# A change to a kernel

A Trainium2 kernel in Tile. Each change is traced through the code before it is run; then its result is given, and at the end why.

## The inputs

From the reference program:

~~~python
D_MODEL = 1024
BATCH = 1
SEQ = 2048
DEPTH = 1
DEC_BATCH = 1
DEC_SEQ = 64
PAST_LEN = 512
CHUNK = 64
D_PLE = 256
D_A = 1024
CONV_W = 3
H_B = 8
K_B = 128
V_B = 128
D_B = H_B * V_B
SPLIT_SIZES = (D_A, D_A, D_A, D_A, H_B * K_B, H_B * K_B, D_B, D_B, D_MODEL, D_MODEL)
N_IN = 4 * D_A + 2 * H_B * K_B + 2 * D_B + 2 * D_MODEL
EPS = 1e-6
QK_SCALE = K_B ** -0.5
kernel_name = 'hybrid_shortconv_hgrn2_stream_step'
_drawn_inputs = setup_inputs
def setup_inputs(seed: int = 0) -> dict:
    key = jax.random.key(seed)
    ks = jax.random.split(key, 20)
    nrm = jax.random.normal
    f32 = jnp.float32
    return {
        'x_prompt': nrm(ks[0], (BATCH, SEQ, D_MODEL), f32),
        'x_sample': nrm(ks[1], (DEC_BATCH, DEC_SEQ, D_MODEL), f32),
        'state_conv': nrm(ks[2], (DEPTH, DEC_BATCH, CONV_W - 1, D_A), f32),
        'state_hgrn': 0.5 * nrm(ks[3], (DEPTH, DEC_BATCH, H_B, K_B, V_B), f32),
        'p_prompt': nrm(ks[4], (DEPTH, BATCH, SEQ, D_PLE), f32),
        'p_sample': nrm(ks[5], (DEPTH, DEC_BATCH, DEC_SEQ, D_PLE), f32),
        'w_in': nrm(ks[6], (DEPTH, D_MODEL, N_IN), f32) * D_MODEL ** -0.5,
        'conv_w': nrm(ks[7], (DEPTH, CONV_W, D_A), f32) * CONV_W ** -0.5,
        'lb_raw': 0.1 * nrm(ks[8], (DEPTH + 1, H_B * K_B), f32),
        'g_pre': 1.0 + 0.05 * nrm(ks[9], (DEPTH, D_MODEL), f32),
        'g_onorm': 1.0 + 0.05 * nrm(ks[10], (DEPTH, D_B), f32),
        'w_a_out': nrm(ks[11], (DEPTH, D_A, D_MODEL), f32) * D_A ** -0.5,
        'w_b_out': nrm(ks[12], (DEPTH, D_B, D_MODEL), f32) * D_B ** -0.5,
        'w_o': nrm(ks[13], (DEPTH, D_MODEL, D_MODEL), f32) * D_MODEL ** -0.5,
        'g_post': 1.0 + 0.05 * nrm(ks[14], (DEPTH, D_MODEL), f32),
        'g_ple': 1.0 + 0.05 * nrm(ks[15], (DEPTH, D_MODEL), f32),
        'w_ple_gate': nrm(ks[16], (DEPTH, D_MODEL, D_MODEL), f32) * D_MODEL ** -0.5,
        'w_ple_proj': nrm(ks[17], (DEPTH, D_PLE, D_MODEL), f32) * D_PLE ** -0.5,
    }
def setup_inputs(seed=0):
    import zlib
    import numpy as np
    out = dict(_drawn_inputs(seed))
    spreads = {}
    factors = {'g_ple': 8.0}
    for name, (base, spread) in spreads.items():
        noise = np.random.default_rng([zlib.crc32(name.encode()), seed]).standard_normal(out[name].shape)
        drawn = base * np.exp(spread * noise) if base else spread * noise
        out[name] = __import__('jax').numpy.asarray(drawn.astype(out[name].dtype))
    for name, factor in factors.items():
        out[name] = (out[name] * factor).astype(out[name].dtype)
    return out
~~~

## The kernel

This version passes the check below. Lines that stand in the diff are not repeated here, as marked.

~~~python
# ... lines 1 to 4 stand in the diff
from concourse.masks import make_identity
from concourse._compat import with_exitstack
F32 = mybir.dt.float32
F32R = mybir.dt.float32r
I32 = mybir.dt.int32
AF = mybir.ActivationFunctionType
ALU = mybir.AluOpType
PSUM = bass.MemoryType.PSUM
P = 128
D = 1024
KB = D // P
NH = 8
CH = 64
SEQ = 2048
DEC = 64
TOK = SEQ + DEC
PLE = 256
EPS = 1e-6
QK_SCALE = 128 ** -0.5
VA, BA, CA, ZA, QQ, FF, IV, ZB, GA, GB = range(10)
W_A, W_B, W_O, W_G = 80, 88, 96, 104
# ... lines 26 to 53 stand in the diff
def hybrid_step(
    ctx: ExitStack,
    tc: tile.TileContext,
    x_tok: bass.AP,
    x_fm: bass.AP,
    p_fm: bass.AP,
    w_blk: bass.AP,
    w_ple: bass.AP,
    vecs: bass.AP,
    hist0: bass.AP,
    s0: bass.AP,
    y_fm: bass.AP,
    conv_p: bass.AP,
    conv_s: bass.AP,
    hgrn_p: bass.AP,
    hgrn_s: bass.AP,
):
# ... lines 71 to 83 stand in the diff
    uid = [0]
    def nm(s):
# ... lines 86 to 92 stand in the diff
    ident = const.tile([P, P], F32, tag="ident", name="ident")
    make_identity(nc, ident)
    ones = const.tile([P, 1], F32, tag="ones", name="ones")
    V.memset(ones, 1.0)
    mhalf = const.tile([P, 1], F32, tag="mhalf", name="mhalf")
    V.memset(mhalf, -0.5)
    caus = const.tile([P, P], I32, tag="caus", name="caus")
    tri = rt(P)
# ... lines 101 to 107 stand in the diff
    for i in range(2):
        t = const.tile([P, NT, P], F32, tag=f"att{i}", name=f"att{i}")
        V.memset(t, 0.0)
        atts.append(t)
    vec = const.tile([P, 9, KB], F32, tag="vec", name="vec")
    G.dma_start(vec, vecs)
    g_pre, g_on, g_post, g_ple = (vec[:, i, :] for i in range(4))
    cw = [vec[:, 4 + i, :] for i in range(3)]
    lb0, lb1 = vec[:, 7, :], vec[:, 8, :]
    lbt = const.tile([P, 4, KB], F32, tag="lbt", name="lbt")
    lb, omlb, nomlb = lbt[:, 0, :], lbt[:, 1, :], lbt[:, 2, :]
    tmp = lbt[:, 3, :]
    V.tensor_tensor(tmp, lb0, lb1, ALU.max)
    V.tensor_tensor(lb, lb0, tmp, ALU.subtract)
    V.tensor_tensor(omlb, lb1, tmp, ALU.subtract)
    A.activation(lb, lb, AF.Exp)
    A.activation(omlb, omlb, AF.Exp)
    V.tensor_tensor(tmp, lb, omlb, ALU.add)
    V.reciprocal(tmp, tmp)
    V.tensor_tensor(lb, lb, tmp, ALU.mult)
    V.tensor_scalar(omlb, lb, -1.0, 1.0, ALU.mult, ALU.add)
    V.tensor_scalar(nomlb, lb, 1.0, -1.0, ALU.mult, ALU.add)
    hist_p = const.tile([P, KB, 2], F32, tag="histp", name="hist_p")
# ... lines 131 to 137 stand in the diff
        else:
            V.tensor_copy(hi, src)
        (V if lo_eng == "dve" else G).tensor_tensor(lo, src, hi.bitcast(F32), ALU.subtract)
    def big_tile(slot):
        return big.tile([P, 2, KB, TB], F32R, tag=slot, name=nm(slot))
    def load_w(idx):
        parts = []
        for hf in range(2):
            raw = wp.tile([P, 4, P], F32, tag="raw", name=nm("raw"), bufs=3)
            SP.dma_start(raw, w_blk[idx, hf])
            hi = wp.tile([P, 4, P], F32R, tag="hi", name=nm("hi"))
            lo = wp.tile([P, 4, P], F32R, tag="lo", name=nm("lo"))
            with tc.high_priority():
# ... lines 151 to 157 stand in the diff
        hi, lo = w[k // 4]
        whi, wlo = hi[:, k % 4, :], lo[:, k % 4, :]
        T.matmul(ps, whi, act[:, 0, k, c], start=k == 0, stop=False)
        T.matmul(ps, whi, act[:, 1, k, c], start=False, stop=False)
        last[0] = T.matmul(ps, wlo, act[:, 0, k, c], start=False, stop=k == KB - 1).ins
    def gemm_ps(s):
        return psg.tile([P, 512], F32, tag="pg", name=nm("pg"))[:, : s["n"]]
    def cols_of(s):
        return slice(s["off"], s["off"] + s["n"])
    def gemm(idx, act, segs):
        w = load_w(idx)
        outs = []
        for s in segs:
            ps = gemm_ps(s)
# ... lines 172 to 177 stand in the diff
        pss = [gemm_ps(s) for _ in idxs]
        for ps, w in zip(pss, ws):
            for k in range(KB - 1):
                mm3(ps, w, act, k, cols_of(s))
        with placed():
            for ps, w in zip(pss, ws):
                mm3(ps, w, act, KB - 1, cols_of(s))
        return pss
    def tiles_of(n):
        return [(i, i * P, min(P, n - i * P)) for i in range((n + P - 1) // P)]
    def rstd_of(ms_ap, out_ap, scale):
        V.tensor_scalar(out_ap, ms_ap, scale, EPS, ALU.mult, ALU.add)
        shape = [out_ap.shape[0], out_ap.shape[1]]
        G.tensor_tensor(out_ap, out_ap, mhalf[: shape[0], :].to_broadcast(shape), ALU.pow)
    def spread(cols, n):
        pb = ps_attn()
        with placed():
            for i, o, ln in tiles_of(n):
                T.matmul(
                    pb[:, o : o + ln], cols[:ln, i : i + 1].to_broadcast([ln, P]), ident[:ln, :ln], start=True, stop=True
                )
        r = rt(n)
        A.copy(r, pb[:, :n])
        return r
    def col_rstd(acc, n):
        pc = ps_attn()
        cols = small.tile([P, NT], F32, tag="cols", name=nm("cols"))
        with placed():
            for i, o, ln in tiles_of(n):
                T.matmul(pc[:ln, i : i + 1], acc[:, o : o + ln], ones, start=True, stop=True)
        nf = n // P
        if nf:
            rstd_of(pc[:, :nf], cols[:, :nf], 1.0 / D)
# ... lines 211 to 216 stand in the diff
            cols = small.tile([P, NT], F32, tag="cols", name=nm("cols"))
# ... lines 218 to 224 stand in the diff
                rstd_of(sc[:ln, 0:1], cols[:ln, i : i + 1], 1.0 / D)
            s["cols"] = cols
        yield
        for s in segs:
            n = s["n"]
# ... lines 230 to 503 stand in the diff
            evac(1, pss[1:])
            j0 = 2
# ... lines 506 to 526 stand in the diff
        rs = spread(cols, n)
        for j in range(KB):
# ... lines 529 to 566 stand in the diff
            yield
    def run(gen, n=None):
        got = None
        for i, got in enumerate(gen):
            if n is not None and i + 1 == n:
                break
# ... lines 573 to 635 stand in the diff
    import numpy as np
    import concourse.bacc as bacc
    from concourse.bass_utils import run_bass_kernel_spmd
    i = {k: np.asarray(v) for k, v in inputs.items()}
# ... lines 640 to 647 stand in the diff
    vecs = np.stack(rows).reshape(9, KB, P).transpose(2, 0, 1)
    arrays = dict(
        x_tok=x,
        x_fm=x.T,
        p_fm=p.T,
        w_blk=w,
        w_ple=blocked(i["w_ple_proj"][0]),
        vecs=vecs,
        hist0=i["state_conv"][0, 0].reshape(2, KB, P).transpose(2, 1, 0),
        s0=i["state_hgrn"][0, 0],
    )
    arrays = {k: np.ascontiguousarray(v) for k, v in arrays.items()}
    outs = dict(y_fm=(D, TOK), conv_p=(P, KB, 2), conv_s=(P, KB, 2), hgrn_p=(NH, P, P), hgrn_s=(NH, P, P))
    nc = bacc.Bacc("TRN2", target_bir_lowering=False, num_devices=1)
    args = {k: nc.dram_tensor(k, a.shape, mybir.dt.from_np(a.dtype), kind="ExternalInput").ap() for k, a in arrays.items()}
    args |= {k: nc.dram_tensor(k, s, F32, kind="ExternalOutput").ap() for k, s in outs.items()}
    with tile.TileContext(nc) as tc:
        hybrid_step(tc, **args)
    r = run_bass_kernel_spmd(nc, [arrays], core_ids=[0]).results[0]
# ... lines 667 to 670 stand in the diff
~~~

## The check

Each version is built for the chip and then run in the instruction-level simulator with its race detector on. The run must end, and the outputs must be finite and agree with the reference within bounds. A version can fail by a data race, a semaphore race, a deadlock, NaN or inf, wrong values, a read of memory that it has not written, or a refusal by the build. The simulator fills memory that was never written with NaN and refuses most reads of bytes that still belong to an earlier tile. Tile gives a tile its slot at its first write; tiles of one tag take their slots in the order in which the code first writes them, while other ready work may be reordered; a deadlock over slots is found when the kernel is built.

## Change 1, to the kernel above

~~~diff
--- before.py
+++ after.py
@@ -1,4 +1,5 @@
 from contextlib import ExitStack, nullcontext
+from functools import partial
 import concourse.bass as bass
 import concourse.tile as tile
 from concourse import mybir
@@ -26,28 +27,29 @@
 LEAD = (1, 1, 5, 1)
 REST = 3
 PRE = 5
-TAIL = (1, 1, 3, 1)
-BLOCKS = [[512], [512], [512], [320, 256]]
+RING = 13
+XB = 3
+TAIL = (1, 1, 4, 1)
+TAIL2 = (1, 1, 3, 1)
+CUT = 512
+BLOCKS = [[288, 288], [512], [512], [512]]
 def plan():
     out, t0 = [], 0
     for sizes in BLOCKS:
-        segs, off = [], 0
-        for n in sizes:
-            g, runs, o = [], [], 0
-            n_p = max(0, min(n, SEQ - t0))
-            while o < n_p:
-                ln = min(2 * CH, n_p - o)
-                g.append(dict(off=o, len=ln, sample=False, first=t0 + o == 0))
-                o += ln
-            if n_p:
-                runs.append((0, n_p, False))
-            if n > n_p:
-                g.append(dict(off=n_p, len=n - n_p, sample=True, first=False))
-                runs.append((n_p, n - n_p, True))
-            segs.append(dict(t0=t0, off=off, n=n, groups=g, runs=runs, last=t0 <= SEQ - 1 < t0 + n))
-            t0 += n
-            off += n
-        out.append(segs)
+        n = sum(sizes)
+        segs = [dict(t0=t0 + sum(sizes[:i]), off=sum(sizes[:i]), n=w) for i, w in enumerate(sizes)]
+        runs, groups = [], []
+        for lo, hi, sample in ((0, CUT, False), (CUT, CUT + DEC, True), (CUT + DEC, TOK, False)):
+            a, b = max(lo, t0) - t0, min(hi, t0 + n) - t0
+            if a < b:
+                runs.append((a, b - a, sample))
+                for o in range(a, b, 2 * CH):
+                    groups.append(dict(off=o, len=min(2 * CH, b - o), sample=sample, first=t0 + o == 0))
+        npair = sum(g["len"] == 2 * CH for g in groups)
+        assert all(g["len"] == 2 * CH for g in groups[:npair])
+        parts = [groups[i : i + 4] for i in range(0, npair, 4)] + [[g] for g in groups[npair:]]
+        out.append(dict(t0=t0, n=n, segs=segs, runs=runs, npair=npair, parts=parts, groups=groups, last=t0 + n == TOK))
+        t0 += n
     assert t0 == TOK
     return out
 @with_exitstack
@@ -71,13 +73,12 @@
     nc = tc.nc
     V, A, G, T, SP = nc.vector, nc.scalar, nc.gpsimd, nc.tensor, nc.sync
     blocks = plan()
-    TB = max(sum(s["n"] for s in b) for b in blocks)
-    NS = max(s["n"] for b in blocks for s in b)
-    NT = (NS + P - 1) // P
+    TB = max(b["n"] for b in blocks)
+    NT = 4
     const = ctx.enter_context(tc.tile_pool(name="const", bufs=1))
     big = ctx.enter_context(tc.tile_pool(name="big", bufs=1))
     wp = ctx.enter_context(tc.tile_pool(name="wp", bufs=4))
-    ring = ctx.enter_context(tc.tile_pool(name="ring", bufs=18))
+    ring = ctx.enter_context(tc.tile_pool(name="ring", bufs=RING))
     small = ctx.enter_context(tc.tile_pool(name="small", bufs=4))
     psg = ctx.enter_context(tc.tile_pool(name="psg", bufs=5, space=PSUM))
     psa = ctx.enter_context(tc.tile_pool(name="psa", bufs=3, space=PSUM))
@@ -86,7 +87,7 @@
         uid[0] += 1
         return f"{s}_{uid[0]}"
     def rt(n=None):
-        t = ring.tile([P, NS + 4], F32, tag="r", name=nm("r"))
+        t = ring.tile([P, TB + 4], F32, tag="r", name=nm("r"))
         return t if n is None else t[:, :n]
     def ps_attn():
         return psa.tile([P, 512], F32, tag="pa", name=nm("pa"))
@@ -101,7 +102,7 @@
     G.memset(tri, 1.0)
     G.affine_select(out=tri, in_=tri, pattern=[[1, P]], compare_op=ALU.is_ge, fill=0.0, base=0, channel_multiplier=-1)
     V.tensor_copy(caus, tri)
-    keep = const.tile([P, NS], F32, tag="keep", name="keep")
+    keep = const.tile([P, TB], F32, tag="keep", name="keep")
     V.memset(keep, 1.0)
     V.memset(keep.rearrange("p (c t) -> p c t", t=CH)[:, :, 0:1], 0.0)
     atts = []
@@ -131,7 +132,7 @@
     V.memset(hist_p, 0.0)
     hist_s = const.tile([P, KB, 2], F32, tag="hists", name="hist_s")
     G.dma_start(hist_s, hist0)
-    state = const.tile([P, NH, P], F32, tag="state", name="state")
+    states = [None] * NH
     def split(src, hi, lo, hi_eng="act", lo_eng="dve"):
         if hi_eng == "act":
             A.copy(hi, src)
@@ -151,7 +152,7 @@
                 split(raw, hi, lo)
             parts.append((hi, lo))
         return parts
-    last = [None]
+    last, hooks = [None], []
     def placed():
         return tc.issue_after(last[0]) if last[0] is not None else nullcontext()
     def mm3(ps, w, act, k, c):
@@ -172,6 +173,8 @@
             for k in range(KB):
                 mm3(ps, w, act, k, cols_of(s))
             outs.append(ps)
+            if hooks:
+                hooks.pop(0)()
         return outs
     def gemm_late(idxs, act, s):
         ws = [load_w(i) for i in idxs]
@@ -211,6 +214,10 @@
         if n % P:
             rstd_of(pc[: n % P, nf : nf + 1], cols[: n % P, nf : nf + 1], 1.0 / D)
         return cols
+    def load_x(s, k):
+        t = ring.tile([P, 512], F32, tag="x", name=nm("x"), bufs=XB)[:, : s["n"]]
+        SP.dma_start(t, x_fm[k * P : (k + 1) * P, s["t0"] : s["t0"] + s["n"]])
+        return t
     def prenorm(segs, h):
         for s in segs:
             n = s["n"]
@@ -218,7 +225,7 @@
             for i, o, ln in tiles_of(n):
                 sc = small.tile([P, 2], F32, tag="ss2", name=nm("ss2"))
                 for hf in range(2):
-                    xt = wp.tile([P, 512], F32, tag="raw", name=nm("xt"), bufs=3)
+                    xt = rt(512)
                     SP.dma_start(xt[:ln], x_tok[s["t0"] + o : s["t0"] + o + ln, hf * 512 : hf * 512 + 512])
                     A.activation(xt[:ln], xt[:ln], AF.Square, accum_out=sc[:ln, hf : hf + 1])
                 V.tensor_tensor(sc[:ln, 0:1], sc[:ln, 0:1], sc[:ln, 1:2], ALU.add)
@@ -230,274 +237,229 @@
             rs = spread(s["cols"], n)
             c = slice(s["off"], s["off"] + n)
             for k in range(KB):
-                xk = rt(n)
-                SP.dma_start(xk, x_fm[k * P : (k + 1) * P, s["t0"] : s["t0"] + n])
+                xk = load_x(s, k)
                 V.scalar_tensor_tensor(xk, xk, g_pre[:, k : k + 1], rs, ALU.mult, ALU.mult)
                 split(xk, h[:, 0, k, c], h[:, 1, k, c])
                 yield
-    def path_a(segs, h, a, js):
-        for j in js:
-            p_c = gemm(CA * 8 + j, h, segs)
-            cs = []
-            for s, ps in zip(segs, p_c):
-                t = rt(s["n"])
-                A.copy(t, ps)
-                cs.append(t)
+    def path_a(bl, h, a):
+        segs, n = bl["segs"], bl["n"]
+        for j in range(KB):
+            ct = rt(n)
+            for s, ps in zip(segs, gemm(CA * 8 + j, h, segs)):
+                A.copy(ct[:, cols_of(s)], ps)
             yield
-            p_v = gemm(VA * 8 + j, h, segs)
-            cv = []
-            for s, ps, ct in zip(segs, p_v, cs):
-                u = rt()
-                pos = 0
-                conv = rt(s["n"])
-                for o, ln, smp in s["runs"]:
-                    hist = hist_s if smp else hist_p
-                    G.tensor_copy(u[:, pos : pos + 2], hist[:, j, :])
-                    V.tensor_tensor(u[:, pos + 2 : pos + 2 + ln], ps[:, o : o + ln], ct[:, o : o + ln], ALU.mult)
-                    G.tensor_copy(hist[:, j, :], u[:, pos + ln : pos + ln + 2])
-                    d = conv[:, o : o + ln]
-                    V.tensor_scalar(d, u[:, pos : pos + ln], cw[0][:, j : j + 1], None, ALU.mult)
-                    for w in (1, 2):
-                        V.scalar_tensor_tensor(d, u[:, pos + w : pos + w + ln], cw[w][:, j : j + 1], d, ALU.mult, ALU.add)
-                    pos += ln + 2
-                cv.append(conv)
+            u, conv = rt(), rt(n)
+            pos = [r[0] + 2 * i for i, r in enumerate(bl["runs"])]
+            hists = [hist_s if r[2] else hist_p for r in bl["runs"]]
+            for q, hist in zip(pos, hists):
+                G.tensor_copy(u[:, q : q + 2], hist[:, j, :])
+            for s, ps in zip(segs, gemm(VA * 8 + j, h, segs)):
+                for (o, ln, _), q in zip(bl["runs"], pos):
+                    lo, hi = max(o, s["off"]), min(o + ln, s["off"] + s["n"])
+                    if lo < hi:
+                        V.tensor_tensor(
+                            u[:, q + 2 + lo - o : q + 2 + hi - o], ps[:, lo - s["off"] : hi - s["off"]], ct[:, lo:hi], ALU.mult
+                        )
+            for (o, ln, _), q, hist in zip(bl["runs"], pos, hists):
+                d = conv[:, o : o + ln]
+                A.mul(d, u[:, q : q + ln], cw[0][:, j : j + 1])
+                for w in (1, 2):
+                    V.scalar_tensor_tensor(d, u[:, q + w : q + w + ln], cw[w][:, j : j + 1], d, ALU.mult, ALU.add)
+                G.tensor_copy(hist[:, j, :], u[:, q + ln : q + ln + 2])
             yield
-            p_z = gemm(ZA * 8 + j, h, segs)
-            zs = []
-            for s, ps in zip(segs, p_z):
-                t = rt(s["n"])
-                A.activation(t, ps, AF.Sigmoid)
-                V.tensor_tensor(t, ps, t, ALU.mult)
-                zs.append(t)
+            z = rt(n)
+            for s, ps in zip(segs, gemm(ZA * 8 + j, h, segs)):
+                A.activation(z[:, cols_of(s)], ps, AF.Sigmoid)
+                V.tensor_tensor(z[:, cols_of(s)], ps, z[:, cols_of(s)], ALU.mult)
             yield
-            p_b = gemm(BA * 8 + j, h, segs)
-            for s, ps, z, conv in zip(segs, p_b, zs, cv):
-                c = slice(s["off"], s["off"] + s["n"])
-                V.tensor_tensor(z, ps, z, ALU.mult)
-                V.tensor_tensor(conv, z, conv, ALU.mult)
-                split(conv, a[:, 0, j, c], a[:, 1, j, c])
+            for s, ps in zip(segs, gemm(BA * 8 + j, h, segs)):
+                V.tensor_tensor(z[:, cols_of(s)], ps, z[:, cols_of(s)], ALU.mult)
+            V.tensor_tensor(conv, z, conv, ALU.mult)
+            split(conv, a[:, 0, j, :n], a[:, 1, j, :n])
             yield
-    def gates(segs, h, idx):
-        sg = []
-        for s, ps in zip(segs, gemm(idx, h, segs)):
-            t = rt(s["n"])
+    def gates(bl, h, idx):
+        t = rt(bl["n"])
+        for s, ps in zip(bl["segs"], gemm(idx, h, bl["segs"])):
+            A.activation(t[:, cols_of(s)], ps, AF.Sigmoid)
+        return t
+    def chunks(t):
+        return t.rearrange("p (c t) -> p c t", t=CH)
+    def head_prep(bl, h, hd):
+        segs, n, npair = bl["segs"], bl["n"], bl["npair"]
+        nch, np1, np3 = n // CH, npair * P, npair * 3 * CH
+        sf, lg, b, eq = rt(n), rt(n), rt(n), rt(n)
+        for s, ps in zip(segs, gemm(FF * 8 + hd, h, segs)):
+            A.activation(sf[:, cols_of(s)], ps, AF.Sigmoid)
+        A.activation(lg, sf, AF.Ln, bias=lb[:, hd : hd + 1], scale=omlb[:, hd : hd + 1])
+        V.tensor_scalar(sf, sf, nomlb[:, hd : hd + 1], omlb[:, hd : hd + 1], ALU.mult, ALU.add)
+        V.tensor_tensor_scan(b, keep[:, :n], lg, 0.0, ALU.mult, ALU.add)
+        ref = chunks(b)[:, :, CH // 2 - 1 : CH // 2]
+        V.tensor_tensor(chunks(lg), chunks(b), ref.to_broadcast([P, nch, CH]), ALU.subtract)
+        qc = small.tile([P, 2, TB // CH], F32, tag="qc", name=nm("qc"))
+        f, r = qc[:, 0, :nch], qc[:, 1, :nch]
+        A.activation(r, ref.rearrange("p c o -> p (c o)"), AF.Exp)
+        A.activation(eq, lg, AF.Exp)
+        A.activation(lg, lg, AF.Exp, scale=-1.0)
+        V.tensor_tensor(f[:, 1:nch], r[:, 1:nch], chunks(eq)[:, : nch - 1, CH - 1], ALU.mult)
+        V.tensor_copy(f[:, 0:1], r[:, 0:1])
+        for g in bl["groups"]:
+            if g["sample"]:
+                c = g["off"] // CH
+                V.tensor_copy(f[:, c : c + 1], r[:, c : c + 1])
+        ke = ring.tile([P, TB // P * 3 * CH + CH], F32, tag="ke", name=nm("ke"), bufs=2)
+        ke4 = ke[:, :np3].rearrange("p (g c t) -> p g c t", c=3, t=CH)
+        f1, f2 = f[:, 0 : 2 * npair : 2], f[:, 1 : 2 * npair : 2]
+        def pairs(t):
+            return t[:, :np1].rearrange("p (g c t) -> p g c t", c=2, t=CH)
+        V.tensor_tensor(ke4[:, :, 0:3:2, :], pairs(sf), pairs(lg), ALU.mult)
+        V.tensor_tensor(ke4[:, :, 1, :], ke4[:, :, 0, :], f2.unsqueeze(2).to_broadcast([P, npair, CH]), ALU.mult)
+        V.tensor_tensor(f2, f2, f1, ALU.mult)
+        if n > np1:
+            V.tensor_tensor(ke[:, np3 : np3 + n - np1], sf[:, np1:n], lg[:, np1:n], ALU.mult)
+        yield
+        qe, qx = rt(n), rt(n)
+        for s, ps in zip(segs, gemm(QQ * 8 + hd, h, segs)):
+            t = qe[:, cols_of(s)]
             A.activation(t, ps, AF.Sigmoid)
-            sg.append(t)
-        return sg
-    def head_prep(segs, h, hd):
-        p_f = gemm(FF * 8 + hd, h, segs)
-        st = []
-        for s, ps in zip(segs, p_f):
-            n, nch = s["n"], s["n"] // CH
-            d = dict()
-            sf = rt(n)
-            A.activation(sf, ps, AF.Sigmoid)
-            lg = rt(n)
-            A.activation(lg, sf, AF.Ln, bias=lb[:, hd : hd + 1], scale=omlb[:, hd : hd + 1])
-            V.tensor_scalar(sf, sf, nomlb[:, hd : hd + 1], omlb[:, hd : hd + 1], ALU.mult, ALU.add)
-            b = rt(n)
-            V.tensor_tensor_scan(b, keep[:, :n], lg, 0.0, ALU.mult, ALU.add)
-            b3 = b.rearrange("p (c t) -> p c t", t=CH)
-            ref = b3[:, :, CH // 2 - 1 : CH // 2]
-            lg3 = lg.rearrange("p (c t) -> p c t", t=CH)
-            V.tensor_tensor(lg3, b3, ref.to_broadcast([P, nch, CH]), ALU.subtract)
-            qc = small.tile([P, 2, NS // CH], F32, tag="qc", name=nm("qc"))
-            r = qc[:, 1, :nch]
-            A.activation(r, ref.rearrange("p c o -> p (c o)"), AF.Exp)
-            eq = rt(n)
-            A.activation(eq, lg, AF.Exp)
-            A.activation(lg, lg, AF.Exp, scale=-1.0)
-            eq3 = eq.rearrange("p (c t) -> p c t", t=CH)
-            f = qc[:, 0, :nch]
-            if nch > 1:
-                V.tensor_tensor(f[:, 1:nch], r[:, 1:nch], eq3[:, : nch - 1, CH - 1], ALU.mult)
-            V.tensor_copy(f[:, 0:1], r[:, 0:1])
-            for g in s["groups"]:
-                if g["sample"] and g["off"]:
-                    c = g["off"] // CH
-                    V.tensor_copy(f[:, c : c + 1], r[:, c : c + 1])
-            npair = sum(g["len"] == P for g in s["groups"])
-            np3 = npair * 3 * CH
-            ke = ring.tile([P, NS // P * 3 * CH], F32, tag="ke", name=nm("ke"), bufs=2)
-            pr = slice(0, npair * P)
-            pair4 = lambda t: t[:, pr].rearrange("p (g c t) -> p g c t", c=2, t=CH)
-            ke4 = ke[:, :np3].rearrange("p (g c t) -> p g c t", c=3, t=CH)
-            if npair:
-                V.tensor_tensor(ke4[:, :, 0:3:2, :], pair4(sf), pair4(lg), ALU.mult)
-                f2 = f[:, 1 : 2 * npair : 2].unsqueeze(2)
-                V.tensor_tensor(ke4[:, :, 1, :], ke4[:, :, 0, :], f2.to_broadcast([P, npair, CH]), ALU.mult)
-                V.tensor_tensor(f[:, 1 : 2 * npair : 2], f[:, 1 : 2 * npair : 2], f[:, 0 : 2 * npair : 2], ALU.mult)
-            if n > npair * P:
-                V.tensor_tensor(ke[:, np3 : np3 + n - npair * P], sf[:, npair * P : n], lg[:, npair * P : n], ALU.mult)
-            d.update(eq=eq, eq3=eq3, f=f, ke=ke, np3=np3, npair=npair)
-            st.append(d)
-        yield st
-        p_q = gemm(QQ * 8 + hd, h, segs)
-        for s, ps, d in zip(segs, p_q, st):
-            n, nch = s["n"], s["n"] // CH
-            sq = rt(n)
-            A.activation(sq, ps, AF.Sigmoid)
-            V.scalar_tensor_tensor(sq, ps, QK_SCALE, sq, ALU.mult, ALU.mult)
-            V.tensor_tensor(sq, sq, d["eq"], ALU.mult)
-            qx = rt(n)
-            V.tensor_tensor(
-                qx.rearrange("p (c t) -> p c t", t=CH),
-                sq.rearrange("p (c t) -> p c t", t=CH),
-                d["f"].unsqueeze(2).to_broadcast([P, nch, CH]),
-                ALU.mult,
-            )
-            d.update(qe=sq, qx=qx)
-        yield
-        p_v = gemm(IV * 8 + hd, h, segs)
-        for s, ps, d in zip(segs, p_v, st):
-            vt = rt(s["n"])
-            A.copy(vt, ps)
-            d["vt"] = vt
-        yield
-        p_z = gemm(ZB * 8 + hd, h, segs)
-        zs = []
-        for s, ps in zip(segs, p_z):
-            t = rt(s["n"])
+            V.scalar_tensor_tensor(t, ps, QK_SCALE, t, ALU.mult, ALU.mult)
+        V.tensor_tensor(qe, qe, eq, ALU.mult)
+        V.tensor_tensor(chunks(qx), chunks(qe), f.unsqueeze(2).to_broadcast([P, nch, CH]), ALU.mult)
+        yield
+        vt = rt(n)
+        for s, ps in zip(segs, gemm(IV * 8 + hd, h, segs)):
+            A.copy(vt[:, cols_of(s)], ps)
+        yield
+        z = rt(n)
+        for s, ps in zip(segs, gemm(ZB * 8 + hd, h, segs)):
+            t = z[:, cols_of(s)]
             A.activation(t, ps, AF.Sigmoid)
             V.tensor_tensor(t, ps, t, ALU.mult)
-            zs.append(t)
-        yield zs
+        yield dict(eq=eq, f=f, ke=ke, np1=np1, np3=np3, qe=qe, qx=qx, vt=vt, z=z, last=bl["last"])
     cnt = [0]
     def cols3(t, nt):
         return t[:, : nt * P].rearrange("p (g c) -> p g c", c=P)
-    def head_attn(segs, hd, st):
-        outs = []
-        for s, d in zip(segs, st):
-            gs = s["groups"]
-            nt = len(gs)
-            npair = d["npair"]
-            ke, np3, qe, qx = d["ke"], d["np3"], d["qe"], d["qx"]
-            def ke_cols(i, g, part):
-                if g["len"] == P:
-                    b0 = i * 3 * CH
-                    return ke[:, b0 : b0 + CH] if part == 0 else ke[:, b0 + CH : b0 + 3 * CH]
-                b0 = np3 + g["off"] - npair * P
+    def head_attn(gs, d, hd, ob):
+        nt, ln = len(gs), gs[0]["len"]
+        o0, n = gs[0]["off"], nt * ln
+        ke, qe, z = d["ke"], d["qe"], d["z"]
+        def tile3():
+            if nt == 1:
+                return small.tile([P, 1, P], F32, tag="one", name=nm("one"))
+            return cols3(rt(), nt)
+        def ke_cols(g, both):
+            if ln == CH:
+                b0 = d["np3"] + g["off"] - d["np1"]
                 return ke[:, b0 : b0 + CH]
-            spans = []
-            if npair:
-                spans.append((slice(0, npair), P))
-            for i in range(npair, nt):
-                spans.append((slice(i, i + 1), CH))
-            p_k, p_v = ps_attn(), ps_attn()
+            b0 = g["off"] // P * 3 * CH
+            return ke[:, b0 + CH : b0 + 3 * CH] if both else ke[:, b0 : b0 + CH]
+        p_k, p_v = ps_attn(), ps_attn()
+        with placed():
             for i, g in enumerate(gs):
-                T.transpose(p_k[: g["len"], i * P : i * P + P], ke_cols(i, g, 1), ident)
-                T.transpose(p_v[: g["len"], i * P : i * P + P], d["vt"][:, g["off"] : g["off"] + g["len"]], ident)
-            kt, vt = cols3(rt(), nt), cols3(rt(), nt)
-            for sl, ln in spans:
-                A.copy(kt[:ln, sl, :], cols3(p_k, nt)[:ln, sl, :])
-                V.tensor_copy(vt[:ln, sl, :], cols3(p_v, nt)[:ln, sl, :])
-            p_a = ps_attn()
-            att = atts[cnt[0] % 2]
-            cnt[0] += 1
+                T.transpose(p_k[:ln, i * P : i * P + P], ke_cols(g, True), ident)
+            for i, g in enumerate(gs):
+                T.transpose(p_v[:ln, i * P : i * P + P], d["vt"][:, g["off"] : g["off"] + ln], ident)
+        kt, v = tile3(), tile3()
+        A.copy(kt[:ln], cols3(p_k, nt)[:ln])
+        A.copy(v[:ln], cols3(p_v, nt)[:ln])
+        p_a = ps_attn()
+        att = atts[cnt[0] % len(atts)]
+        cnt[0] += 1
+        with placed():
             for i, g in enumerate(gs):
                 o = g["off"]
-                T.matmul(p_a[:CH, i * P : i * P + CH], ke_cols(i, g, 0), qe[:, o : o + CH], start=True, stop=True)
-                if g["len"] == P:
-                    T.matmul(p_a[:, i * P + CH : i * P + P], ke_cols(i, g, 1), qe[:, o + CH : o + P], start=True, stop=True)
-            pa3 = cols3(p_a, nt)
-            for sl, ln in spans:
-                k = sl.stop - sl.start
-                V.copy_predicated(att[:CH, sl, :ln], caus[:CH, :ln].unsqueeze(1).to_broadcast([CH, k, ln]), pa3[:CH, sl, :ln])
+                T.matmul(p_a[:CH, i * P : i * P + CH], ke_cols(g, False), qe[:, o : o + CH], start=True, stop=True)
                 if ln == P:
-                    V.copy_predicated(
-                        att[CH:, sl, CH:], caus[CH:, CH:].unsqueeze(1).to_broadcast([CH, k, CH]), pa3[CH:, sl, CH:]
-                    )
-            p_u = ps_attn()
+                    T.matmul(p_a[:, i * P + CH : i * P + P], ke_cols(g, True), qe[:, o + CH : o + P], start=True, stop=True)
+        pa3 = cols3(p_a, nt)
+        V.copy_predicated(att[:CH, :nt, :ln], caus[:CH, :ln].unsqueeze(1).to_broadcast([CH, nt, ln]), pa3[:CH, :, :ln])
+        if ln == P:
+            V.copy_predicated(att[CH:, :nt, CH:], caus[CH:, CH:].unsqueeze(1).to_broadcast([CH, nt, CH]), pa3[CH:, :, CH:])
+        yield
+        p_u = ps_attn()
+        with placed():
+            for i in range(nt):
+                T.matmul(p_u[:, i * P : i * P + P], kt[:ln, i, :], v[:ln, i, :], start=True, stop=True)
+        ss = tile3()
+        prevs = []
+        sample = gs[0]["sample"]
+        if sample:
+            cur = small.tile([P, P], F32, tag="s0", name=nm("s0"), bufs=2)
+            G.dma_start(cur, s0[hd])
+        else:
+            cur = states[hd]
+        for i, g in enumerate(gs):
+            u = p_u[:, i * P : i * P + P]
+            c = (g["off"] + ln) // CH - 1
+            if g["first"]:
+                prevs.append(None)
+                V.tensor_copy(ss[:, i, :], u)
+            else:
+                prevs.append(cur)
+                V.scalar_tensor_tensor(ss[:, i, :], cur, d["f"][:, c : c + 1], u, ALU.mult, ALU.add)
+            cur = ss[:, i, :]
+        end = small.tile([P, P], F32, tag="state", name=nm("state"), bufs=NH + 2)
+        V.tensor_scalar(end, cur, d["eq"][:, c * CH + CH - 1 : c * CH + CH], None, ALU.mult)
+        if sample:
+            G.dma_start(hgrn_s[hd], end)
+        else:
+            states[hd] = end
+            if d["last"]:
+                G.dma_start(hgrn_p[hd], end)
+        yield
+        p_o = ps_attn()
+        with placed():
             for i, g in enumerate(gs):
-                ln = g["len"]
-                T.matmul(p_u[:, i * P : i * P + P], kt[:ln, i, :], vt[:ln, i, :], start=True, stop=True)
-            ss = cols3(rt(), nt)
-            prev = []
-            cur = state[:, hd, :]
-            for i, g in enumerate(gs):
-                u = p_u[:, i * P : i * P + P]
-                if g["sample"]:
-                    cur = small.tile([P, P], F32, tag="s0", name=nm("s0"), bufs=2)
-                    G.dma_start(cur, s0[hd])
-                prev.append(None if g["first"] else cur)
-                c = (g["off"] + g["len"]) // CH - 1
-                if g["first"]:
-                    V.tensor_copy(ss[:, i, :], u)
-                else:
-                    V.scalar_tensor_tensor(ss[:, i, :], cur, d["f"][:, c : c + 1], u, ALU.mult, ALU.add)
-                cur = ss[:, i, :]
-                end = i + 1 == nt or gs[i + 1]["sample"]
-                if g["sample"]:
-                    fin = small.tile([P, P], F32, tag="sf", name=nm("sf"), bufs=2)
-                    V.tensor_scalar(fin, cur, d["eq3"][:, c, CH - 1 : CH], None, ALU.mult)
-                    G.dma_start(hgrn_s[hd], fin)
-                elif end:
-                    d["fin"] = (cur, d["eq3"][:, c, CH - 1 : CH])
-            p_o = ps_attn()
-            for i, g in enumerate(gs):
-                ln, o = g["len"], g["off"]
+                o = g["off"]
                 dst = p_o[:ln, i * P : i * P + P]
-                T.matmul(dst, att[:ln, i, :ln], vt[:ln, i, :], start=True, stop=prev[i] is None)
-                if prev[i] is not None:
-                    T.matmul(dst, qx[:, o : o + ln], prev[i], start=False, stop=True)
-            if "fin" in d:
-                V.tensor_scalar(state[:, hd, :], d["fin"][0], d["fin"][1], None, ALU.mult)
-            if s["last"]:
-                G.dma_start(hgrn_p[hd], state[:, hd, :])
-            on = cols3(rt(), nt)
-            ms = small.tile([P, NT], F32, tag="cols", name=nm("ms"))
-            po3 = cols3(p_o, nt)
-            for sl, ln in spans:
-                k = sl.stop - sl.start
-                A.activation(on[:ln, sl, :], po3[:ln, sl, :], AF.Square)
-                V.tensor_reduce(ms[:ln, sl], on[:ln, sl, :], axis=mybir.AxisListType.X, op=ALU.add)
-                rstd_of(ms[:ln, sl], ms[:ln, sl], 1.0 / P)
-                V.tensor_tensor(on[:ln, sl, :], po3[:ln, sl, :], ms[:ln, sl].unsqueeze(2).to_broadcast([ln, k, P]), ALU.mult)
-            outs.append(on)
-        return outs
-    def head_out(segs, hd, ons, zs, ob):
-        for s, on, z in zip(segs, ons, zs):
-            n = s["n"]
-            p_t = ps_attn()
-            with placed():
-                for i, g in enumerate(s["groups"]):
-                    ln = g["len"]
-                    T.transpose(p_t[:, g["off"] : g["off"] + ln], on[:ln, i, :], ident[:ln, :ln])
-            V.scalar_tensor_tensor(z, p_t[:, :n], g_on[:, hd : hd + 1], z, ALU.mult, ALU.mult)
-            c = slice(s["off"], s["off"] + n)
-            split(z, ob[:, 0, hd, c], ob[:, 1, hd, c])
-    def path_b(segs, h, ob):
-        prev = None
+                T.matmul(dst, att[:ln, i, :ln], v[:ln, i, :], start=True, stop=prevs[i] is None)
+                if prevs[i] is not None:
+                    T.matmul(dst, d["qx"][:, o : o + ln], prevs[i], start=False, stop=True)
+        on = tile3()
+        ms = small.tile([P, NT], F32, tag="cols", name=nm("ms"))
+        po3 = cols3(p_o, nt)
+        A.activation(on[:ln], po3[:ln], AF.Square)
+        V.tensor_reduce(ms[:ln, :nt], on[:ln], axis=mybir.AxisListType.X, op=ALU.add)
+        rstd_of(ms[:ln, :nt], ms[:ln, :nt], 1.0 / P)
+        V.tensor_tensor(on[:ln], po3[:ln], ms[:ln, :nt].unsqueeze(2).to_broadcast([ln, nt, P]), ALU.mult)
+        yield
+        p_t = ps_attn()
+        with placed():
+            for i in range(nt):
+                T.transpose(p_t[:, i * ln : i * ln + ln], on[:ln, i, :], ident[:ln, :ln])
+        c = slice(o0, o0 + n)
+        V.scalar_tensor_tensor(z[:, c], p_t[:, :n], g_on[:, hd : hd + 1], z[:, c], ALU.mult, ALU.mult)
+        split(z[:, c], ob[:, 0, hd, c], ob[:, 1, hd, c])
+        yield
+    def path_b(bl, h, ob):
+        sg, d = [], None
+        def fills():
+            for j in range(4):
+                sg.append(gates(bl, h, GB * 8 + j))
+                yield
         for hd in range(NH + 1):
-            steps = head_prep(segs, h, hd) if hd < NH else iter(())
-            st = next(steps, None)
-            if hd == NH:
-                sg = [gates(segs, h, GB * 8)]
-            if prev:
-                ons = head_attn(segs, hd - 1, prev[0])
-            if hd == NH:
-                sg.append(gates(segs, h, GB * 8 + 1))
-            next(steps, None)
-            next(steps, None)
-            if prev:
-                head_out(segs, hd - 1, ons, prev[1], ob)
-            zs = next(steps, None)
-            prev = (st, zs)
-        sg.append(gates(segs, h, GB * 8 + 2))
+            if d:
+                attn = [head_attn(gs, d, hd - 1, ob) for gs in bl["parts"]]
+                hooks.extend(partial(next, g) for _ in range(4) for g in attn)
+            for d in head_prep(bl, h, hd) if hd < NH else fills():
+                pass
+            assert not hooks
         return sg
-    def sum_squares(j, src, acc, n):
+    def sum_squares(j, src, acc, n, eng):
         if j == 0:
             A.activation(acc, src, AF.Square)
         else:
             sq = rt(n)
             A.activation(sq, src, AF.Square)
-            V.tensor_tensor(acc, acc, sq, ALU.add)
-    def final_out(segs, mg, xo):
-        accs = [rt(s["n"]) for s in segs]
+            eng.tensor_tensor(acc, acc, sq, ALU.add)
+    def final_out(segs, mg, xo, acc, end):
         def evac(j, pss):
-            for s, ps, acc in zip(segs, pss, accs):
-                V.tensor_copy(xo[:, j, cols_of(s)], ps)
-                sum_squares(j, ps, acc, s["n"])
+            for s, ps in zip(segs, pss):
+                c = cols_of(s)
+                if end:
+                    A.copy(xo[:, j, c], ps)
+                else:
+                    V.tensor_copy(xo[:, j, c], ps)
+                sum_squares(j, ps, acc[:, c], s["n"], V)
         if len(segs) == 1:
             pss = gemm_late([W_O, W_O + 1], mg, segs[0])
             evac(0, pss[:1])
@@ -506,21 +468,23 @@
         else:
             j0 = 0
         for j in range(j0, KB):
-            yield accs
+            yield
             evac(j, gemm(W_O + j, mg, segs))
-        yield accs
-    def final_norm(s, xo, acc, h2):
+        yield
+    def final_norm(s, xo, acc, acc2, h2, eng):
         n, c = s["n"], cols_of(s)
+        acc, acc2 = acc[:, c], acc2[:, c]
         cols = col_rstd(acc, n)
+        xs = [load_x(s, j) for j in range(XB)]
         yield
         rs = spread(cols, n)
-        acc2 = rt(n)
         for j in range(KB):
-            xk = rt(n)
-            SP.dma_start(xk, x_fm[j * P : (j + 1) * P, s["t0"] : s["t0"] + n])
+            if j + XB < KB:
+                xs.append(load_x(s, j + XB))
+            xk = xs[j]
             V.scalar_tensor_tensor(xo[:, j, c], xo[:, j, c], g_post[:, j : j + 1], rs, ALU.mult, ALU.mult)
             V.tensor_tensor(xo[:, j, c], xo[:, j, c], xk, ALU.add)
-            sum_squares(j, xo[:, j, c], acc2, n)
+            sum_squares(j, xo[:, j, c], acc2, n, eng)
         yield
         cols = col_rstd(acc2, n)
         yield
@@ -529,38 +493,38 @@
             t = rt(n)
             V.scalar_tensor_tensor(t, xo[:, j, c], g_ple[:, j : j + 1], rs, ALU.mult, ALU.mult)
             split(t, h2[:, 0, j, c], h2[:, 1, j, c])
-    def load_p(segs):
+    def load_p(bl):
+        n = bl["n"]
         ph = []
+        for k in range(2):
+            raw = rt(n)
+            SP.dma_start(raw, p_fm[k * P : (k + 1) * P, bl["t0"] : bl["t0"] + n])
+            hi = ring.tile([P, TB + 4], F32R, tag="r", name=nm("phi"))[:, :n]
+            lo = ring.tile([P, TB + 4], F32R, tag="r", name=nm("plo"))[:, :n]
+            split(raw, hi, lo)
+            ph.append((hi, lo))
+        return ph
+    def ple(j, segs, ph):
+        raw = wp.tile([P, 4, P], F32, tag="raw", name=nm("raw"), bufs=3)[:, :2, :]
+        SP.dma_start(raw, w_ple[j])
+        whi = wp.tile([P, 4, P], F32R, tag="hi", name=nm("hi"))[:, :2, :]
+        wlo = wp.tile([P, 4, P], F32R, tag="lo", name=nm("lo"))[:, :2, :]
+        with tc.high_priority():
+            split(raw, whi, wlo)
         for s in segs:
-            n = s["n"]
-            row = []
-            for k in range(2):
-                raw = rt(n)
-                SP.dma_start(raw, p_fm[k * P : (k + 1) * P, s["t0"] : s["t0"] + n])
-                hi = ring.tile([P, NS + 4], F32R, tag="r", name=nm("phi"))[:, :n]
-                lo = ring.tile([P, NS + 4], F32R, tag="r", name=nm("plo"))[:, :n]
-                split(raw, hi, lo)
-                row.append((hi, lo))
-            ph.append(row)
-        return ph
-    def final_gate(segs, xo, h2, ph):
+            pp, c = gemm_ps(s), cols_of(s)
+            for k, (hi, lo) in enumerate(ph):
+                T.matmul(pp, whi[:, k, :], hi[:, c], start=k == 0, stop=False)
+                T.matmul(pp, whi[:, k, :], lo[:, c], start=False, stop=False)
+                last[0] = T.matmul(pp, wlo[:, k, :], hi[:, c], start=False, stop=k == 1).ins
+            yield pp
+    def final_gate(segs, xo, h2, pps):
         for j in range(KB):
             p_g = gemm(W_G + j, h2, segs)
-            raw = wp.tile([P, 4, P], F32, tag="raw", name=nm("raw"), bufs=3)[:, :2, :]
-            SP.dma_start(raw, w_ple[j])
-            whi = wp.tile([P, 4, P], F32R, tag="hi", name=nm("hi"))[:, :2, :]
-            wlo = wp.tile([P, 4, P], F32R, tag="lo", name=nm("lo"))[:, :2, :]
-            split(raw, whi, wlo)
-            for s, ps, row in zip(segs, p_g, ph):
-                n = s["n"]
-                c = slice(s["off"], s["off"] + n)
+            for s, ps, pp in zip(segs, p_g, pps(j)):
+                n, c = s["n"], cols_of(s)
                 t = rt(n)
                 A.activation(t, ps, AF.Sigmoid)
-                pp = psg.tile([P, 512], F32, tag="pg", name=nm("pg"))[:, :n]
-                for k, (hi, lo) in enumerate(row):
-                    T.matmul(pp, whi[:, k, :], hi, start=k == 0, stop=False)
-                    T.matmul(pp, whi[:, k, :], lo, start=False, stop=False)
-                    T.matmul(pp, wlo[:, k, :], hi, start=False, stop=k == 1)
                 V.tensor_tensor(t, pp, t, ALU.mult)
                 V.tensor_tensor(t, t, xo[:, j, c], ALU.add)
                 SP.dma_start(y_fm[j * P : (j + 1) * P, s["t0"] : s["t0"] + n], t)
@@ -573,63 +537,76 @@
         return got
     slots = ["X", "Y"]
     h = big_tile(slots[0])
-    run(prenorm(blocks[0], h))
+    run(prenorm(blocks[0]["segs"], h))
     a = big_tile("Z")
-    lead = path_a(blocks[0], h, a, range(KB))
-    for bi, segs in enumerate(blocks):
+    lead = path_a(blocks[0], h, a)
+    for bi, bl in enumerate(blocks):
+        segs, n = bl["segs"], bl["n"]
         run(lead)
         m = big.tile([P, KB, TB], F32, tag="M", name=nm("m"))
         for j in range(KB):
-            sg = gates(segs, h, GA * 8 + j)
-            for s, t, ps in zip(segs, sg, gemm(W_A + j, a, segs)):
-                V.tensor_tensor(m[:, j, cols_of(s)], ps, t, ALU.mult)
+            sg = gates(bl, h, GA * 8 + j)
+            for s, ps in zip(segs, gemm(W_A + j, a, segs)):
+                V.tensor_tensor(m[:, j, cols_of(s)], ps, sg[:, cols_of(s)], ALU.mult)
         ob = big_tile(slots[1])
-        sgs = path_b(segs, h, ob)
+        sgs = path_b(bl, h, ob)
         mg = big_tile("Z")
         for j in range(KB):
-            sg = sgs[j] if j < len(sgs) else gates(segs, h, GB * 8 + j)
-            for s, t, ps in zip(segs, sg, gemm(W_B + j, ob, segs)):
-                c = cols_of(s)
-                V.tensor_tensor(t, ps, t, ALU.mult)
-                V.tensor_tensor(t, t, m[:, j, c], ALU.add)
-                split(t, mg[:, 0, j, c], mg[:, 1, j, c])
+            sg = sgs[j] if j < len(sgs) else gates(bl, h, GB * 8 + j)
+            for s, ps in zip(segs, gemm(W_B + j, ob, segs)):
+                V.tensor_tensor(sg[:, cols_of(s)], ps, sg[:, cols_of(s)], ALU.mult)
+            V.tensor_tensor(sg, sg, m[:, j, :n], ALU.add)
+            split(sg, mg[:, 0, j, :n], mg[:, 1, j, :n])
         xo = big.tile([P, KB, TB], F32, tag="M", name=nm("xo"))
         h2 = big_tile(slots[0])
         slots.reverse()
-        if bi + 1 < len(blocks):
+        if not bl["last"]:
             h = big_tile(slots[0])
-            pre = prenorm(blocks[bi + 1], h)
+            pre = prenorm(blocks[bi + 1]["segs"], h)
             run(pre, 1)
-            out = final_out(segs, mg, xo)
-            accs = run(out, 1)
+            acc = rt(n)
+            out = final_out(segs, mg, xo, acc, False)
+            run(out, 1)
             for _ in range(PRE):
-                run(pre, 2)
+                run(pre, 2 * len(segs))
                 run(out, 1)
             run(pre)
             run(out)
             a = big_tile("Z")
-            lead = path_a(blocks[bi + 1], h, a, range(KB))
-            norms = [final_norm(s, xo, acc, h2) for s, acc in zip(segs, accs)]
-            ph = load_p(segs)
-            for n in LEAD:
-                run(lead, n)
+            lead = path_a(blocks[bi + 1], h, a)
+            acc2 = rt(n)
+            norms = [final_norm(s, xo, acc, acc2, h2, V) for s in segs]
+            for q in LEAD:
+                run(lead, q)
                 for g in norms:
                     run(g, 1)
             run(lead, REST)
-            run(final_gate(segs, xo, h2, ph))
+            run(final_gate(segs, xo, h2, partial(ple, segs=segs, ph=load_p(bl))))
         else:
-            s0, s1 = segs
-            acc0 = run(final_out([s0], mg, xo))[0]
-            out1 = final_out([s1], mg, xo)
-            acc1 = run(out1, 1)[0]
-            gate0, gate1 = (final_gate([s], xo, h2, load_p([s])) for s in segs)
-            for fill, s, acc in ((out1, s0, acc0), (gate0, s1, acc1)):
-                g = final_norm(s, xo, acc, h2)
-                for n in TAIL:
-                    run(fill, n)
-                    run(g, 1)
-                run(fill)
-            run(gate1)
+            (s,) = segs
+            acc, acc2 = rt(n), rt(n)
+            run(final_out(segs, mg, xo, acc, True))
+            half = n // 2
+            hs = [dict(t0=s["t0"] + o, off=s["off"] + o, n=half) for o in (0, half)]
+            norms = [final_norm(q, xo, acc, acc2, h2, G) for q in hs]
+            pp = big.tile([P, KB, TB], F32, tag=slots[0], name=nm("pp"))
+            ph = load_p(bl)
+            def ple_all():
+                for j in range(KB):
+                    for ps in ple(j, segs, ph):
+                        A.copy(pp[:, j, : s["n"]], ps)
+                    yield
+            fill = ple_all()
+            for i, n in enumerate(TAIL):
+                run(fill, n)
+                run(norms[0], 1)
+            run(fill)
+            gate = [final_gate([q], xo, h2, lambda j, q=q: [pp[:, j, cols_of(q)]]) for q in hs]
+            for n in TAIL2:
+                run(gate[0], n)
+                run(norms[1], 1)
+            run(gate[0])
+            run(gate[1])
     G.dma_start(conv_p, hist_p)
     G.dma_start(conv_s, hist_s)
 def kernel(**inputs):
@@ -640,8 +617,10 @@
     def blocked(w):
         k, n = w.shape
         return w.reshape(k // P, P, n // P, P).transpose(2, 1, 0, 3)
-    x = np.concatenate([i["x_prompt"][0], i["x_sample"][0]], 0)
-    p = np.concatenate([i["p_prompt"][0, 0], i["p_sample"][0, 0]], 0)
+    def tokens(prompt, sample):
+        return np.concatenate([prompt[:CUT], sample, prompt[CUT:]], 0)
+    x = tokens(i["x_prompt"][0], i["x_sample"][0])
+    p = tokens(i["p_prompt"][0, 0], i["p_sample"][0, 0])
     w = np.concatenate([blocked(i[k][0]) for k in ("w_in", "w_a_out", "w_b_out", "w_o", "w_ple_gate")], 0)
     w = w.reshape(-1, P, 2, 4, P).transpose(0, 2, 1, 3, 4)
     rows = [i[k][0] for k in ("g_pre", "g_onorm", "g_post", "g_ple")] + list(i["conv_w"][0]) + list(i["lb_raw"])
@@ -667,4 +646,5 @@
     y = np.ascontiguousarray(r["y_fm"].T)
     conv = [np.ascontiguousarray(r[k].transpose(2, 1, 0)).reshape(1, 1, 2, D) for k in ("conv_p", "conv_s")]
     st = [r[k].reshape(1, 1, NH, P, P) for k in ("hgrn_p", "hgrn_s")]
-    return y[:SEQ].reshape(1, SEQ, D), y[SEQ:].reshape(1, DEC, D), conv[0], st[0], conv[1], st[1]
+    xp = np.concatenate([y[:CUT], y[CUT + DEC :]], 0).reshape(1, SEQ, D)
+    return xp, y[CUT : CUT + DEC].reshape(1, DEC, D), conv[0], st[0], conv[1], st[1]
~~~

### Trace

1. Hunks in order.
 - Constants and `plan()`: RING=13, XB=3, blocks `[[288, 288], [512], [512], [512]]`, sample tokens at 512..575, one dict per block.
 - Pools: `TB`=576, NT=4, ring 18→13 slots of `TB + 4`, `keep` widened, `state` replaced by small-pool tiles in `states`.
 - `hooks`, popped in `gemm`.
 - `load_x`, tag "x", bufs=XB; `prenorm` uses it, and `rt(512)` for squares.
 - `path_a`, `gates`, `head_prep`: block-wide tiles.
 - `head_attn`: four-yield generator, tags "one", "s0", "state".
 - `path_b`: queues hooks.
 - `final_out`, `final_norm`: shared `acc`, `acc2`, prefetched `xs`.
 - `load_p`, `ple`, `final_gate`, main loop, tail with `pp`, host reordering.

2. Plan by hand. Block 0: t0=0, n=576, runs (0,512,prompt) and (512,64,sample). Groups are at 0,128,256,384 (len 128) and 512 (len 64), so npair=4 and there are two parts. Block 1: t0=576, one run (0,512), four pairs. Block 3: t0=1600, 1600+512=2112=TOK, so `last` is true. The host slices at CUT match.

3. Space in bytes per partition, rounded to 32. big: 3×36864+18432=129024. wp: 11×2048=22528. ring: 13×2336+3×2048+2×3328=43168. small: cols 128, ss2 128, qc 384, one 2048, s0 1024, state 5120 = 8832. const: 512+32+32+512+2304+4096+288+128+128=8032. The sum is 211584. The Trainium skill's SBUF page gives about 208 KiB usable, so it fits by about 1,200 on the printed tiles.

4. Does `u` overflow in `path_a`? In block 0, `pos` is [0, 514]. Segment 0 writes u[2:290]. Segment 1 writes u[290:514] from ps[0:224] and u[516:580] from ps[224:288]. The width is 580, so the last column fits exactly. History reads u[512:514] and u[578:580], both written. `A.mul` takes a [P,1] multiplier; the ScalarE page allows scale as a per-partition pointer operand.

5. Do hooks balance? Block 0: 4 gemms × 2 segments = 8 pops, against 4 rounds × 2 generators = 8. Other blocks: 4 against 4. `head_attn` has four yields, so no `next` raises StopIteration. `fills()` also runs four gemms, so `assert not hooks` holds.

6. Attention values. `ke` is 832 wide and the sample group reads 768:832, written by the `n > np1` branch. For the sample c=8, f[8] is reset to r[8] and the start is `s0`. For the first prompt group `prevs` is None. `att` positions outside `caus` keep their zero. p_a[:64, 0:64] and p_a[:, 64:128] cover what is read. In code order, live "one" tiles peak at two (kt and v, then v and ss) against bufs 4. Live "state" tiles peak at 8 plus one new, against 10. Live ring tiles: old eq, qe, qx, z, then kt, v, then new sf, lg, b, eq make about 10, under 13.

7. Big tags. h2 takes the slot of h after the last GB gate. The next h takes the slot of ob after W_B. In the tail `pp` takes the old ob slot. Each previous tile has its last reader earlier in the code.

8. Tag "x" has three slots. Who holds them? `prenorm` allocates one, uses it and frees it per k: harmless. `final_norm` does `xs = [load_x(s, j) for j in range(XB)]` and then yields with all three unread. Their readers, `V.tensor_tensor(xo[:, j, c], xo[:, j, c], xk, ALU.add)`, stand after that yield.

9. How many such generators are open at once? `norms = [final_norm(s, xo, acc, acc2, h2, V) for s in segs]`. Block 0 has two segments and is not last. The loop is `for q in LEAD: run(lead, q); for g in norms: run(g, 1)`. So the write order in tag "x" is: g0's x0,x1,x2, then g1's y0,y1,y2, and only in the next round g0's x3..x7 and g1's y3..y7.

10. Can reordering rescue the y loads? y0 waits for a slot. g0's second stage is other work: its `rs` and its j=0,1,2 updates need only x0,x1,x2, so they can run. They free the three slots, and these go to y0,y1,y2. That part alone does not hang.

11. Then x3. It is first written after y2 and needs a slot; all three hold y0,y1,y2. A slot returns only after g1's j=0 update reads y0. That update needs g1's `rs = spread(cols, n)`, whose tile comes from `rt(n)`, tag "r". What precedes it in tag "r"? In g0's second stage, `sum_squares` does `sq = rt(n)` for j=1..7, all written in the code before g1's `rs`. g0's sq for j=3 squares xo[:, 3, c] after the addition of x3. So x3 waits for y0's reader, y0's reader waits for g1's rs, g1's rs waits its turn behind g0's sq3, and sq3 waits for x3. The cycle closes.

12. Could the free ring slots break it? No: the block is order of first write within tag "r", not a shortage among 13. Had g1's `rs` been allowed ahead, y0 would drain, but tiles of one tag are first written in code order. Could y0 wait behind x3 instead? Tag "x" has the same rule. Nothing stands between g0's and g1's second stages that writes `rs` earlier.

13. Remaining places. Blocks 1 and 2 have one segment, so only one set of three is open. In the tail `norms[0]` finishes through `TAIL` before `norms[1]` starts its stages, so three slots suffice there. `PRE` with `2 * len(segs)` steps 4 at a time over 8 yields of block 1 and simply exhausts the generator. `pps(j)` yields one PSUM tile per segment in block 0, consumed at once. Nothing there adds a fault.

14. Weighing. Arithmetic, bounds and printed space hold; space is the tightest passing item. The one fault is in block 0: two open `final_norm` generators each prefetch XB=3 tiles from a three-slot tag, with the second's `rs` ordered behind the first's squares. It follows from slot order on every schedule, so the forecast is a deadlock over slots reported while the kernel is built, before any values exist.

Verdict before the run: it deadlocks (chance of passing: 6 in 100).

### Result

The version deadlocked.

~~~text
DeadlockException: Deadlock detected!
Tile x_1279_8387 (needed by I-8388, InstDMACopy from kernel.py::219) is waiting for a slot of tag 'x' of pool 'ring' (bufs=3); all of that tag's slots are held by x_1265_8330, x_1266_8332, x_1267_8334.
Tile pg_1355_8724 (needed by I-8725, InstMatmult from kernel.py::161) is waiting for a slot of tag 'pg' of pool 'psg' (bufs=5); all of that tag's slots are held by pg_1312_8502, pg_1319_8541, pg_1327_8583, pg_1336_8624, pg_1344_8667.
Tile hi_1387_8873 (needed by I-8875, InstTensorCopy from kernel.py::138) is waiting for a slot of tag 'hi' of pool 'wp' (bufs=4); all of that tag's slots are held by hi_1350_8714, hi_1353_8720, hi_1378_8832, hi_1381_8838.
Tile raw_1397_8920 (needed by I-8921, InstDMACopy from kernel.py::148) is waiting for a slot of tag 'raw' of pool 'wp' (bufs=3); all of that tag's slots are held by raw_1386_8871, raw_1389_8877, raw_1394_8914.
If the tiles on a line above must be live at the same time, raise bufs= for their tag or give some of them another tag.
  line 643, in kernel: with tile.TileContext(nc) as tc:
~~~

## Trying a fix

Steps 8 to 11 found this fault. In block 0, x_1279 is the fourth load of the first `final_norm`; x_1265, x_1266 and x_1267 are the second generator's prefetches. The 'pg', 'hi' and 'raw' lines are later work. A repair must share the three slots; doubling them costs 6144 bytes against about 1,200 spare.

~~~diff
--- before.py
+++ after.py
@@ -472,14 +472,14 @@
             evac(j, gemm(W_O + j, mg, segs))
         yield
-    def final_norm(s, xo, acc, acc2, h2, eng):
+    def final_norm(s, xo, acc, acc2, h2, eng, xb=XB):
         n, c = s["n"], cols_of(s)
         acc, acc2 = acc[:, c], acc2[:, c]
         cols = col_rstd(acc, n)
-        xs = [load_x(s, j) for j in range(XB)]
+        xs = [load_x(s, j) for j in range(xb)]
         yield
         rs = spread(cols, n)
         for j in range(KB):
-            if j + XB < KB:
-                xs.append(load_x(s, j + XB))
+            if j + xb < KB:
+                xs.append(load_x(s, j + xb))
             xk = xs[j]
             V.scalar_tensor_tensor(xo[:, j, c], xo[:, j, c], g_post[:, j : j + 1], rs, ALU.mult, ALU.mult)
@@ -576,5 +576,5 @@
             lead = path_a(blocks[bi + 1], h, a)
             acc2 = rt(n)
-            norms = [final_norm(s, xo, acc, acc2, h2, V) for s in segs]
+            norms = [final_norm(s, xo, acc, acc2, h2, V, XB // len(segs)) for s in segs]
             for q in LEAD:
                 run(lead, q)
~~~

In block 0 each generator now prefetches 3 // 2 = 1 tile, so two slots are held and the third takes the first generator's next load. Each later load waits only for an earlier update of that same generator, and the cycle is gone. Blocks 1 and 2 and the tail keep three. No space is added. The remaining risk is a fault in later blocks or in values that the deadlock hid; the counts by hand show none. Chance of passing: 85 in 100.

The patched version passed the check.

The run confirms that one prefetch per generator in block 0 removes the cycle; the patched version was not run on a chip. The patch cures the fault for the check and gives up two of three early loads per segment there. "Each later load waits only for an earlier update of that same generator" is too strong: the second generator's later loads can also wait for the first's last updates. "A repair must share the three slots" is too strong as well: doubling is not needed, since a fourth slot would break this cycle. Its 2048 bytes also exceed the roughly 1,200 to spare, so it would have to be paid for by another tag.

## Why change 1 failed

A prefetch may hold slots across a yield only if the tiles that its readers need, in every tag, can be written without waiting for a tile that needs one of those slots. This rests on the stated order of first writes within a tag and on the deadlock message. Before the change, `xk = rt(n)` stood inside the j loop after `rs`, so no load was held unread across a yield.

On a chip. The build stops while the instructions are being ordered, so no program exists and nothing reaches a chip.

The trace in hindsight. Steps 8 to 11 decided it and hold: unread loads kept across a yield, two generators open in block 0, and the second `rs` behind `sq` for j=3. The holders in the message support step 10, since they are the second generator's loads. The patched version leaves the order in tag "r" as it was and passes, so fewer held slots suffice.

Recounted from the printed shapes, step 3 again gives 211584 bytes with about 1,200 to spare; step 5 gives 8 pops for 8 hooks in block 0 and 4 for 4 elsewhere. The patched version passed with those lines unchanged, which supports these checks and the values.

To carry over. When a change makes interleaved generators prefetch tiles before a yield, and the unread tiles can together fill their tag, list the order of first writes in every tag each reader needs. A tile such as `rs`, queued behind the other generator's work, can close a cycle even with free slots in its own tag.
